# Final RMS norm shared between VectorE and GpSimd, with the last square moved to VectorE and filler matmuls in the tail

A Trainium2 kernel in raw Bass, reviewed for correctness before it was run.

## The reference

~~~python
import jax, jax.numpy as jnp
from jax import lax
import numpy as np
D_MODEL = 1024
BATCH = 1
SEQ = 512
DEPTH = 1
CHUNK = 64
EPS = 1e-6
ROPE_THETA = 10000.0
NEG_INF = -1e30
ATT_HEADS = 8
ATT_KV_HEADS = 2
ATT_HEAD_DIM = D_MODEL // ATT_HEADS
WINDOW = 128
WINDOW_CHUNKS = WINDOW // CHUNK
RET_HEADS = D_MODEL // 256
RET_QK_DIM = 256
RET_V_DIM = 512
PEER_HEADS = 8
N_KEYS = 128
N_EXPERTS = N_KEYS * N_KEYS
PEER_QUERY_DIM = 256
PEER_TOPK = 16
PEER_TOKEN_BLOCK = 128
PLE_DIM = 256
ATT_Q_W = ATT_HEADS * ATT_HEAD_DIM
ATT_KV_W = ATT_KV_HEADS * ATT_HEAD_DIM
RET_QK_W = RET_HEADS * RET_QK_DIM
RET_V_W = RET_HEADS * RET_V_DIM
IN_SPLITS = (ATT_Q_W, ATT_KV_W, ATT_KV_W, RET_QK_W, RET_QK_W, RET_V_W, RET_V_W, D_MODEL, D_MODEL)
IN_W = sum(IN_SPLITS)
kernel_name = "hybrid_swa_retention_peer_block"
def rms_norm(x, g):
    xf = x.astype(jnp.float32)
    y = xf * lax.rsqrt(jnp.mean(xf * xf, axis=-1, keepdims=True) + EPS)
    return (y * g.astype(jnp.float32)).astype(x.dtype)
def rope_tables(seq, dim):
    inv = 1.0 / (ROPE_THETA ** (jnp.arange(0, dim, 2, dtype=jnp.float32) / dim))
    ang = jnp.arange(seq, dtype=jnp.float32)[:, None] * inv[None, :]
    return jnp.cos(ang), jnp.sin(ang)
def apply_rope(t, cos, sin):
    t1, t2 = jnp.split(t.astype(jnp.float32), 2, axis=-1)
    c = cos[None, :, None, :]
    s = sin[None, :, None, :]
    return jnp.concatenate([t1 * c - t2 * s, t1 * s + t2 * c], axis=-1).astype(t.dtype)
def sliding_window_gqa(q, k, v, sinks):
    B, S, Hq, Dh = q.shape
    Hkv = k.shape[2]
    G = Hq // Hkv
    nc = S // CHUNK
    qc = q.reshape(B, nc, CHUNK, Hkv, G, Dh)
    def band(t):
        tc = t.reshape(B, nc, CHUNK, Hkv, Dh)
        shifted = [jnp.pad(tc, ((0, 0), (j, 0), (0, 0), (0, 0), (0, 0)))[:, :nc]
                   for j in range(WINDOW_CHUNKS - 1, -1, -1)]
        return jnp.concatenate(shifted, axis=2)
    kb, vb = band(k), band(v)
    scores = jnp.einsum('bcqhgd,bckhd->bchgqk', qc, kb,
                        preferred_element_type=jnp.float32) * (Dh ** -0.5)
    chunk_id = jnp.arange(nc)[:, None]
    key_offset = (WINDOW_CHUNKS - 1) - jnp.arange(WINDOW_CHUNKS * CHUNK)[None, :] // CHUNK
    valid = chunk_id >= key_offset
    scores = jnp.where(valid[None, :, None, None, None, :], scores, NEG_INF)
    sink = jnp.broadcast_to(sinks.astype(jnp.float32).reshape(1, 1, Hkv, G, 1, 1),
                            scores.shape[:-1] + (1,))
    probs = jax.nn.softmax(jnp.concatenate([scores, sink], axis=-1), axis=-1)[..., :-1]
    out = jnp.einsum('bchgqk,bckhd->bcqhgd', probs.astype(v.dtype), vb)
    return out.reshape(B, S, Hq * Dh)
def retention(q, k, v):
    B, S, H, dk = q.shape
    dv = v.shape[-1]
    nc = S // CHUNK
    log_gamma = jnp.log(1.0 - 2.0 ** (-5.0 - jnp.arange(H, dtype=jnp.float32)))
    pos = jnp.arange(CHUNK, dtype=jnp.float32)
    diff = pos[:, None] - pos[None, :]
    decay = jnp.where(diff >= 0,
                      jnp.exp(log_gamma[:, None, None] * jnp.maximum(diff, 0.0)[None]), 0.0)
    qf = q.astype(jnp.float32).reshape(B, nc, CHUNK, H, dk)
    kf = k.astype(jnp.float32).reshape(B, nc, CHUNK, H, dk) * (dk ** -0.5)
    vf = v.astype(jnp.float32).reshape(B, nc, CHUNK, H, dv)
    inner = jnp.einsum('bcnhd,bcmhd->bchnm', qf, kf) * decay[None, None]
    y_inner = jnp.einsum('bchnm,bcmhe->bcnhe', inner, vf)
    k_decay = jnp.exp(log_gamma[None, :] * (CHUNK - 1.0 - pos)[:, None])
    q_decay = jnp.exp(log_gamma[None, :] * (pos + 1.0)[:, None])
    chunk_decay = jnp.exp(log_gamma * CHUNK)
    def step(state, inp):
        qc, kc, vc = inp
        y = jnp.einsum('bnhd,bhde->bnhe', qc * q_decay[None, :, :, None], state)
        state = state * chunk_decay[None, :, None, None] + jnp.einsum(
            'bmhd,bmhe->bhde', kc * k_decay[None, :, :, None], vc)
        return state, y
    init = jnp.zeros((B, H, dk, dv), jnp.float32)
    _, y_cross = lax.scan(step, init, (jnp.swapaxes(qf, 0, 1), jnp.swapaxes(kf, 0, 1),
                                       jnp.swapaxes(vf, 0, 1)))
    y = y_inner + jnp.swapaxes(y_cross, 0, 1)
    return y.reshape(B, S, H, dv)
def peer(h, w_query, sub_keys, expert_down, expert_up):
    B, S, D = h.shape
    half = PEER_QUERY_DIM // 2
    q = (h @ w_query).reshape(B, S, PEER_HEADS, 2, half).astype(jnp.float32)
    sk = sub_keys.astype(jnp.float32)
    s1 = jnp.einsum('bshd,kd->bshk', q[..., 0, :], sk[0])
    s2 = jnp.einsum('bshd,kd->bshk', q[..., 1, :], sk[1])
    v1, i1 = lax.top_k(s1, PEER_TOPK)
    v2, i2 = lax.top_k(s2, PEER_TOPK)
    cand = (v1[..., :, None] + v2[..., None, :]).reshape(B, S, PEER_HEADS, PEER_TOPK * PEER_TOPK)
    cand_idx = (i1[..., :, None] * N_KEYS + i2[..., None, :]).reshape(B, S, PEER_HEADS, PEER_TOPK * PEER_TOPK)
    top_s, top_pos = lax.top_k(cand, PEER_TOPK)
    expert_idx = jnp.take_along_axis(cand_idx, top_pos, axis=-1)
    gates = jax.nn.softmax(top_s, axis=-1)
    n_tok = B * S
    nb = n_tok // PEER_TOKEN_BLOCK
    hk = PEER_HEADS * PEER_TOPK
    hb = h.reshape(nb, PEER_TOKEN_BLOCK, D)
    ib = expert_idx.reshape(nb, PEER_TOKEN_BLOCK, hk)
    gb = gates.reshape(nb, PEER_TOKEN_BLOCK, hk)
    def block(args):
        hx, idx, g = args
        u = jnp.take(expert_down, idx, axis=0)
        act = jax.nn.gelu(jnp.einsum('td,ted->te', hx, u, preferred_element_type=jnp.float32))
        vv = jnp.take(expert_up, idx, axis=0)
        return jnp.einsum('te,ted->td', (act * g).astype(hx.dtype), vv)
    y = lax.map(block, (hb, ib, gb))
    return y.reshape(B, S, D)
def setup_inputs(seed: int = 0) -> dict:
    key = jax.random.key(seed)
    ks = jax.random.split(key, 20)
    f32 = jnp.float32
    nrm = lambda k, shape, scale: jax.random.normal(k, shape, f32) * scale
    gain = lambda k, shape: 1.0 + 0.02 * jax.random.normal(k, shape, f32)
    return {
        "x": nrm(ks[0], (BATCH, SEQ, D_MODEL), 1.0),
        "p": nrm(ks[1], (DEPTH, BATCH, SEQ, PLE_DIM), 1.0),
        "mix_norm": gain(ks[2], (DEPTH, D_MODEL)),
        "w_in": nrm(ks[3], (DEPTH, D_MODEL, IN_W), D_MODEL ** -0.5),
        "attn_sinks": nrm(ks[4], (DEPTH, ATT_HEADS), 1.0),
        "w_o_att": nrm(ks[5], (DEPTH, ATT_Q_W, D_MODEL), ATT_Q_W ** -0.5),
        "w_o_ret": nrm(ks[6], (DEPTH, RET_V_W, D_MODEL), RET_V_W ** -0.5),
        "w_out": nrm(ks[7], (DEPTH, D_MODEL, D_MODEL), D_MODEL ** -0.5),
        "ffn_norm": gain(ks[8], (DEPTH, D_MODEL)),
        "w_peer_query": nrm(ks[9], (DEPTH, D_MODEL, PEER_HEADS * PEER_QUERY_DIM), D_MODEL ** -0.5),
        "peer_sub_keys": nrm(ks[10], (DEPTH, 2, N_KEYS, PEER_QUERY_DIM // 2), (PEER_QUERY_DIM // 2) ** -0.5),
        "peer_down": nrm(ks[11], (DEPTH, N_EXPERTS, D_MODEL), D_MODEL ** -0.5),
        "peer_up": nrm(ks[12], (DEPTH, N_EXPERTS, D_MODEL), PEER_HEADS ** -0.5),
        "ple_norm": gain(ks[13], (DEPTH, D_MODEL)),
        "w_ple_gate": nrm(ks[14], (DEPTH, D_MODEL, D_MODEL), D_MODEL ** -0.5),
        "w_ple_proj": nrm(ks[15], (DEPTH, PLE_DIM, D_MODEL), PLE_DIM ** -0.5),
        "final_norm": gain(ks[16], (D_MODEL,)),
    }
def reference(x, p, mix_norm, w_in, attn_sinks, w_o_att, w_o_ret, w_out, ffn_norm,
              w_peer_query, peer_sub_keys, peer_down, peer_up, ple_norm, w_ple_gate,
              w_ple_proj, final_norm):
    B, S, D = x.shape
    cos_a, sin_a = rope_tables(S, ATT_HEAD_DIM)
    cos_r, sin_r = rope_tables(S, RET_QK_DIM)
    split_points = [int(v) for v in np.cumsum(IN_SPLITS)[:-1]]
    for i in range(DEPTH):
        h = rms_norm(x, mix_norm[i])
        z = h @ w_in[i]
        aq, ak, av, rq, rk, rv, rg, ga, gr = jnp.split(z, split_points, axis=-1)
        aq = apply_rope(aq.reshape(B, S, ATT_HEADS, ATT_HEAD_DIM), cos_a, sin_a)
        ak = apply_rope(ak.reshape(B, S, ATT_KV_HEADS, ATT_HEAD_DIM), cos_a, sin_a)
        av = av.reshape(B, S, ATT_KV_HEADS, ATT_HEAD_DIM)
        y_att = sliding_window_gqa(aq, ak, av, attn_sinks[i]) @ w_o_att[i]
        rq = apply_rope(rq.reshape(B, S, RET_HEADS, RET_QK_DIM), cos_r, sin_r)
        rk = apply_rope(rk.reshape(B, S, RET_HEADS, RET_QK_DIM), cos_r, sin_r)
        rv = rv.reshape(B, S, RET_HEADS, RET_V_DIM)
        yr = retention(rq, rk, rv)
        mu = jnp.mean(yr, axis=-1, keepdims=True)
        var = jnp.mean(jnp.square(yr - mu), axis=-1, keepdims=True)
        yr = (yr - mu) * lax.rsqrt(var + EPS)
        yr = jax.nn.silu(rg.reshape(B, S, RET_HEADS, RET_V_DIM).astype(jnp.float32)) * yr
        y_ret = yr.reshape(B, S, RET_V_W).astype(x.dtype) @ w_o_ret[i]
        merged = jax.nn.sigmoid(ga) * y_att + jax.nn.sigmoid(gr) * y_ret
        x = x + merged @ w_out[i]
        x = x + peer(rms_norm(x, ffn_norm[i]), w_peer_query[i], peer_sub_keys[i],
                     peer_down[i], peer_up[i])
        gate = jax.nn.sigmoid(rms_norm(x, ple_norm[i]) @ w_ple_gate[i])
        x = x + gate * (p[i] @ w_ple_proj[i])
    return rms_norm(x, final_norm)
_drawn_inputs = setup_inputs
def setup_inputs(seed=0):
    import zlib
    import numpy as np
    out = dict(_drawn_inputs(seed))
    spreads = {}
    factors = {'attn_sinks': 8.0, 'ple_norm': 38.508, 'final_norm': 8.173}
    for name, (base, spread) in spreads.items():
        noise = np.random.default_rng([zlib.crc32(name.encode()), seed]).standard_normal(out[name].shape)
        drawn = base * np.exp(spread * noise) if base else spread * noise
        out[name] = __import__('jax').numpy.asarray(drawn.astype(out[name].dtype))
    for name, factor in factors.items():
        out[name] = (out[name] * factor).astype(out[name].dtype)
    return out
~~~

## The kernel before

This version passed the check below.

Parts that the change does not touch are left out, as marked.

~~~python
from contextlib import ExitStack
import numpy as np
import concourse.bass as bass
from concourse import mybir
F32 = mybir.dt.float32
F32R = mybir.dt.float32r
U32 = mybir.dt.uint32
ALU = mybir.AluOpType
ACT = mybir.ActivationFunctionType
AX_X, AX_XY = mybir.AxisListType.X, mybir.AxisListType.XY
D, S, CHUNK, EPS = 1024, 512, 64, 1e-6
AH, AKV, ADH = 8, 2, 128
RH, RDK, RDV = 4, 256, 512
PH, NKEY, TOPK = 8, 128, 16
PLE = 256
NEG = -1e30
P = 128
KT = D // P
TT = S // P
LOWEST = -3.0e38
AQ0, AK0, AV0 = 0, AH * ADH, AH * ADH + AKV * ADH
RQ0 = AV0 + AKV * ADH
# ... lines 23 to 26 left out
UW = 1024
RAW = 4
RING = 8
FILLERS = [("gr", KT - 2), ("gr", KT - 1), ("ga", 0), ("ga", 1)]
# ... lines 31 to 52 left out
UNITS = weight_units()
NU = len(UNITS)
UNIT = {k: n for n, k in enumerate(UNITS)}
DN0, UP0 = UNIT[("dn", 0)], UNIT[("up", 0)]
LEAD = 5
# ... lines 58 to 77 left out
OUT = {k: n for n, k in enumerate(projection_outputs())}
ASIDE = (("rk", 0), ("rk", 1))
SLOT = {k: n for n, k in enumerate(k for k in OUT if k not in ASIDE)}
LAST_UNIT = {}
# ... lines 82 to 92 left out
USED_AT = {}
# ... lines 94 to 99 left out
        _units = [LAST_UNIT[_k]]
    for _u in _units:
        USED_AT[_u] = _n
S_AT = [sum(S - P * i for i in range(j)) for j in range(TT)]
SMALL = 3 * P + 4 * KT + AH + 2 * NKEY
SCRATCH = 15104
HALVES = (slice(0, S // 2), slice(S // 2, S))
TD = S - P
TDT = TD // P
NX = 32
TZ = TD - NX
TG = 32
NTG = TD // TG
JQ = 4
STEP = 8
FIRST_Z = 7
EXP_AT, SELECT_AT = 4, 6
AHEAD = 2
RAW_Q = 4
NPAIR = PH * TOPK
WIDE_ROWS, NARROW = 4, 4
NWIDE = WIDE_ROWS * TOPK
NCAND = NWIDE + (TOPK - WIDE_ROWS) * NARROW
U_SLOTS = 4
V_SLOTS = 6
PLAIN_HEADS = 4
DOTS_DECODE, DOTS_HEAD = 2, 13
DOTS_EXP, DOTS_SELECT = 5, 5
DOTS_EARLY = (PH - 1) * DOTS_DECODE + (PH - PLAIN_HEADS) * DOTS_HEAD + DOTS_EXP + DOTS_SELECT
DOT_QUADS = ((1, 3, 5, 7, 9, 10, 11, 13, 14, 15),
             (0, 1, 3, 4, 5, 6, 8, 9, 10, 11, 13, 14, 15),
             (0, 1, 2, 3, 4, 5, 6, 8, 9, 10, 11, 12, 15),
             (0, 1, 3, 4, 5, 6, 8, 9, 10, 11, 13, 14, 15),
             (0, 1, 3, 4, 5, 6, 8, 9, 10, 11, 13, 14, 15),
             (0, 1, 3, 4, 5, 6, 8, 9, 10, 11, 13, 14, 15))
NMAIN = DOTS_EARLY + 3
NROWS = NPAIR + NX
REP_AT, TOK_AT, EXTRA_TURN = (0, 2), (2, 6), 5
NGATE = sum(map(len, DOT_QUADS))
NLAST = NROWS - DOTS_EARLY - NGATE
AXPY_LAG = 8
FETCH_AT = (3, 3, 4, 4, 5, 6, 7, 7, 8, 8, 9, 9, 10, 10, 11, 11, 12, 13, 14, 16, 17, 19, 20, 21, 22,
# ... lines 142 to 148 left out
def row_of(s):
    if NMAIN <= s < NMAIN + NX:
        return True, s - NMAIN
    return False, s if s < NMAIN else s - NX
def up_unit_of(n):
    return 15 * n // 16
FETCH_DOWN, FETCH_UP, ADD_UP_AT = {}, {}, {}
# ... lines 156 to 160 left out
def block_program(nc, xT_d, w_d, small_d, rope_r_d, decay_d, rope_a_d, mask_d, pT_d, down_d, up_d, out_d):
    gate_d = nc.dram_tensor("gate_scratch", (NTG, P, NKEY * TG), F32, kind="Internal").ap()
    act_d = nc.dram_tensor("act_scratch", (NKEY // 2, P, 2 * TD), F32, kind="Internal").ap()
    x_d = nc.dram_tensor("x_scratch", (P, KT, S), F32, kind="Internal").ap()
    with ExitStack() as ctx:
        def sb(name, shape, dt=F32):
            return ctx.enter_context(nc.sbuf_tensor(name, shape, dt))
        def sem(name):
            return ctx.enter_context(nc.semaphore(name))
        xT = sb("xT", [P, KT, S])
        raw = sb("raw", [P, RAW, UW])
        w_hi = sb("w_hi", [P, RING, UW], F32R)
        w_lo = sb("w_lo", [P, RING, UW], F32R)
        h_hi = sb("h_hi", [P, KT, S], F32R)
        h_lo = sb("h_lo", [P, KT, S], F32R)
        b_hi = sb("b_hi", [P, KT, S], F32R)
# ... lines 177 to 258 left out
        bank = ctx.enter_context(nc.psum_tensor("bank", [P, 8, 512], F32))
# ... lines 260 to 276 left out
        u_hi_ready, u_ready = sem("u_hi_ready"), sem("u_ready")
        sq_ready, sq_used, ss_done = sem("sq_ready"), sem("sq_used"), sem("ss_done")
        ms_ready, rms_ready = sem("ms_ready"), sem("rms_ready")
        inv_ready, spread_done = sem("inv_ready"), sem("spread_done")
        normed_ready = sem("normed_ready")
        h_hi_ready, h_ready = sem("h_hi_ready"), sem("h_ready")
        x_ready = sem("x_ready")
        rot_ready = sem("rot_ready")
        rs_done, rs_ready = sem("rs_done"), sem("rs_ready")
# ... lines 286 to 302 left out
        x_spilled, x_back = sem("x_spilled"), sem("x_back")
        ident_ready = sem("ident_ready")
        extra_ready, extra_dotted, extra_gelu = sem("extra_ready"), sem("extra_dotted"), sem("extra_gelu")
        extra_gated = sem("extra_gated")
        filled, copies_ready = sem("filled"), sem("copies_ready")
        htok_done, expert_ready, dot_done = sem("htok_done"), sem("expert_ready"), sem("dot_done")
        u_landed = [sem(f"u_landed{i}") for i in range(U_SLOTS)]
        v_landed = [sem(f"v_landed{i}") for i in range(V_SLOTS)]
        keysT_ready, dots_gelu, act_sparse_ready = sem("keysT_ready"), sem("dots_gelu"), sem("act_sparse_ready")
        axpy_done, up_tile_done = sem("axpy_done"), sem("up_tile_done")
        y_act_ready, y_dve_ready, yT_done = sem("y_act_ready"), sem("y_dve_ready"), sem("yT_done")
        z_done, act_ready = sem("z_done"), sem("act_ready")
        act_written = [sem("act_written0"), sem("act_written1")]
        gate_landed = [sem(f"gate_landed{i}") for i in range(3)]
        acts_landed = [sem(f"acts_landed{i}") for i in range(3)]
        wgt_ready, wgt_hi_ready, wgt_split = sem("wgt_ready"), sem("wgt_hi_ready"), sem("wgt_split")
        up_done, up_added = sem("up_done"), sem("up_added")
        p_hi_ready, p_split, pproj_ready = sem("p_hi_ready"), sem("p_split"), sem("pproj_ready")
        scaled_ready = sem("scaled_ready")
        final_ready, stored = sem("final_ready"), sem("stored")
        dve_step = sem("dve_step")
        block = ctx.enter_context(nc.Block())
        w_rounds = w_d[0:NU // RAW * RAW].rearrange("(r s) p n -> s r p n", s=RAW)
        gate_quads = gate_d.rearrange("g p (i b n) -> b i p g n", b=2, n=JQ * TG)
        act_quads = act_d.rearrange("(i b a) p n -> b i p a n", b=2, a=2)
        gate_pairs = gate_d.rearrange("(i b) p n -> b i p n", b=2)
        act_pairs = act_d.rearrange("(i a) p n -> a i p n", a=STEP // 2)
        def scattered(q):
            return bank[:, 2 + q % 2, :].rearrange("p (t j) -> p t j", t=4)
        keys_T = keysT.rearrange("p n (i b c) -> p n i b c", i=NTG // 2, b=2)
        gates_T = bank[:, 6, 0:TD].rearrange("p (i b c) -> p i b c", i=NTG // 2, b=2)
        iota_p = bank[:, 6, TD:S]
        idx_p, ids_p = bank[:, 7, 0:P], bank[:, 7, P:P + TOPK]
        u1_p, wide_p = bank[:, 6, 0:P].bitcast(U32), bank[:, 6, P:2 * P]
        val_p = bank[:, 6, 2 * P:2 * P + TT * TOPK].rearrange("p (t k) -> p t k", t=TT)
        gsum_p, raw_gates = bank[:, 6, 0:TT * PH], bank[:, 7, :]
        row_col = bank[:, 7, 2 * P:S].rearrange("p (h t a k) -> p h t a k", h=2, t=TT, a=2)
        h_tok = bank[:, 4:6, :].rearrange("p b n -> p (b n)")
        y_sparse = bank[:, 4:6, :].rearrange("p b n -> p (b n)")
        UP_BANKS = ((6, 7), (2, 3), (0, 1))
        YT_BANKS = (6, 7, 2, 3, 4, 5, 6, 7)
# ... lines 344 to 347 left out
        def last_gate(x):
            return bank[:, 5 - 3 * x, HALVES[x]]
        def wait_output(eng, key):
            eng.wait_ge(proj_done, OUT[key] + 1)
# ... lines 352 to 358 left out
                eng.wait_ge(proj_done, USED_AT[u] + 1)
        def free_of(key):
            return pg_free if key[0] == "pg" else proj_free[SLOT[key] % 2]
        @block.sync
        def _(sp):
            sp.dma_start(raw[:, 0, :], w_d[0]).then_inc(landed[0], 16)
            sp.dma_start(small[:, :], small_d).then_inc(small_landed, 16)
            for i in range(KT // 2):
                sp.dma_start(xT[:, 2 * i:2 * i + 2, :], xT_d[:, 2 * i:2 * i + 2, :]).then_inc(x_landed[i], 16)
            for s in range(1, RAW):
                sp.dma_start(raw[:, s, :], w_d[s]).then_inc(landed[s], 16)
            with sp.Fori(1, NU // RAW) as r:
                for s in range(RAW):
                    sp.wait_ge(lo_done, RAW * r + (s - RAW + 1))
                    sp.dma_start(raw[:, s, :], w_rounds[s][r]).then_inc(landed[s], 16)
            for u in range(NU // RAW * RAW, NU):
                sp.wait_ge(lo_done, u - RAW + 1)
                sp.dma_start(raw[:, u % RAW, :], w_d[u]).then_inc(landed[u % RAW], 16)
            for k in range(KT):
                sp.wait_ge(final_ready, k + 1)
                sp.dma_start(out_d[:, k, :], final[:, k, :]).then_inc(stored, 16)
            sp.wait_ge(stored, 16 * KT)
        @block.gpsimd
        def _(pool):
            def lower(s):
                return nc.gpsimd.tensor_tensor(w_lo[:, s, :], raw[:, s % RAW, :], w_hi[:, s, :].bitcast(F32),
                                               ALU.subtract)
            first = min(FETCH_DOWN) // RING
            with pool.Fori(0, first) as r:
                for s in range(RING):
                    pool.wait_ge(hi_done, RING * r + (s + 1))
                    lower(s).then_inc(lo_done, 1)
            for u in range(first * RING, NU):
                pool.wait_ge(hi_done, u + 1)
                lower(u % RING).then_inc(lo_done, 1)
                for r in FETCH_DOWN.get(u, ()):
                    extra, n = row_of(r)
                    if r == 0:
                        pool.wait_ge(x_spilled, 16)
                        pool.wait_ge(sq_ready, 2 * KT)
                        pool.wait_ge(h_ready, 3 * KT)
                    if extra:
                        pool.wait_ge(extra_ready, 1)
                    elif n % TOPK == 0:
                        pool.wait_ge(expert_ready, n // TOPK + 1)
                    if r >= U_SLOTS:
                        pool.wait_ge(dot_done, r - U_SLOTS + 1)
                    ids = expert_extra if extra else expert_of
                    pool.indirect_dma_start(u_ring[:, r % U_SLOTS, :], None, down_d,
                                            bass.IndirectOffsetOnAxis(ap=ids[:, n:n + 1], axis=0)
                                            ).then_inc(u_landed[r % U_SLOTS], 16)
                for n in FETCH_UP.get(u, ()):
                    if n == 0:
                        for b in range(2):
                            pool.wait_ge(gate_written[b], 16 * (NTG // 2))
                        pool.wait_ge(p_split, 2)
                    if n >= V_SLOTS:
                        pool.wait_ge(axpy_done, n - V_SLOTS + 1)
                    pool.indirect_dma_start(v_slot(n), None, up_d,
                                            bass.IndirectOffsetOnAxis(ap=expert_of[:, n:n + 1], axis=0)
                                            ).then_inc(v_landed[n % V_SLOTS], 16)
        @block.scalar
        def _(sc):
            ahead = [0]
            tiles = [0]
            def upper(u, u_mod):
                s = u_mod % RAW
                sc.wait_ge(landed[s], 4 * (u - s) + 16)
                if isinstance(u, int) and u >= RING:
                    wait_used(sc, u - RING)
                nc.scalar.activation(w_hi[:, u_mod, :], raw[:, s, :], ACT.Copy).then_inc(hi_done, 1)
            def run_ahead(u):
                while ahead[0] <= min(u, NU - 1):
                    upper(ahead[0], ahead[0] % RING)
                    ahead[0] += 1
            def output(key):
                run_ahead(LAST_UNIT[key] + 4)
                wait_output(sc, key)
                return proj_bank(key)
            def to_tile(key, func):
# ... lines 439 to 453 left out
            def square(r, k):
                if k >= 3:
                    sc.wait_ge(sq_used, (KT - 1) * r + k - 2)
                elif k > 0 and r > 0:
                    sc.wait_ge(sq_used, (KT - 1) * r)
                dst = sq[:, k % 2, :] if k else ssum_p if r < 2 else ssum
                nc.scalar.activation(dst, xT[:, k, :], ACT.Square).then_inc(sq_ready, 1)
            def gained_upper(r, k, dst):
                nc.scalar.activation(dst[:, k, :], xT[:, k, :], ACT.Copy,
                                     scale=gains[:, r, k:k + 1]).then_inc(u_hi_ready, 1)
            def root(r):
                sc.wait_ge(ms_ready, r + 1)
                nc.scalar.activation(rms4, rms4, ACT.Sqrt).then_inc(rms_ready, 1)
            def norm_upper(r, k):
                sc.wait_ge(normed_ready, KT * r + k + 1)
                nc.scalar.activation(h_hi[:, k, :], normed[:, k % 2, :], ACT.Copy).then_inc(h_hi_ready, 1)
            run_ahead(0)
            sc.wait_ge(small_landed, 16)
# ... lines 472 to 486 left out
            def transposed_upper(i, cs):
                for c in cs:
                    sc.wait_ge(tr_done, 4 * i + c + 1)
                    nc.scalar.activation(b_hi[:, c, :], bank[:, 6 + c % 2, :], ACT.Copy).then_inc(b_hi_ready, 1)
            for i in range(RH):
                if i > 0:
# ... lines 493 to 499 left out
                for t in range(TT):
                    src = output(("rv", i, t))
                    if i > 0 and t == 0:
                        sc.wait_ge(y_done, TT * i)
                    nc.scalar.activation(r_v_hi[:, t, :], src, ACT.Copy).then_inc(rv_hi_ready, 1)
                    if i > 0 and t == 0:
                        transposed_upper(i - 1, (2, 3))
# ... lines 507 to 517 left out
            for t in range(TT):
                src = output(("av", t))
                nc.scalar.activation(a_v[:, t, :], src[:, 0:AKV * ADH], ACT.Copy).then_inc(av_ready, 1)
                sc.wait_ge(av_ready, t + 1)
                sc.sem_inc(free_of(("av", t)), 1)
# ... lines 523 to 528 left out
            for i in range(AH + 4):
# ... lines 530 to 541 left out
                if 0 <= i - 3 < AH:
# ... lines 543 to 546 left out
                    nc.scalar.activation(a_pT.rearrange("p t b q -> p (t b q)"),
                                         bank[:, 5:7, :].rearrange("p a b -> p (a b)"), ACT.Copy).then_inc(pT_ready, 1)
                if 0 <= i - 4 < AH:
                    h = i - 4
                    if i == AH + 3:
                        run_ahead(UNIT[FILLERS[3]] + 4)
                    sc.wait_ge(pv_done, h + 1)
                    nc.scalar.activation(b_hi[:, h, :], bank[:, 7, :], ACT.Copy).then_inc(b_hi_ready, 1)
            nc.scalar.activation(ident_r[:, :], ident, ACT.Copy).then_inc(ident_ready, 1)
            for m in range(1, KT):
                to_tile(("ga", m), ACT.Sigmoid)
            for m in range(KT):
                sc.wait_ge(yacc_ready, RH * KT + m + 1)
                nc.scalar.activation(h_hi[:, m, :], merged(m), ACT.Copy).then_inc(h_hi_ready, 1)
                run_ahead(UNIT[("ga", KT - 1)] + 4 + m)
            for m in range(KT):
                run_ahead(UNIT[("out", m)] + 4)
                sc.wait_ge(x_ready, m + 1)
                gained_upper(1, m, b_hi)
                square(1, m)
            sc.dma_start(x_d, xT[:, :, :]).then_inc(x_spilled, 16)
            def key_scores(m):
                sc.wait_ge(ks_done, m + 1)
                if m >= 8:
                    sc.wait_ge(s12_free, m - 7)
                nc.scalar.activation(s12[:, m % 8].rearrange("p t k -> p (t k)"), bank[:, 2 + m % 2, :],
                                     ACT.Copy).then_inc(s12_ready, 1)
            run_ahead(UNIT[("pq", 0)] + 4)
            root(1)
# ... lines 576 to 584 left out
            for m in range(RAW_Q, 2 * PH):
                src = output(("pq", m))
                sc.wait_ge(ks_done, m - 1)
                nc.scalar.activation(tile2[:, m % 2, :], src, ACT.Copy).then_inc(qp_ready, 1)
                sc.wait_ge(qp_ready, m + 1)
                sc.sem_inc(free_of(("pq", m)), 1)
# ... lines 591 to 609 left out
            def stage_gates(j, q):
# ... lines 611 to 614 left out
                nc.scalar.activation(stage[:, b, :, t:t + 4], scattered(q).rearrange("p t j -> p j t"),
                                     ACT.Copy).then_inc(stage_ready, 1)
            def store_gates(j, b):
                sc.wait_ge(stage_ready, 16 * j + 8 * (b + 1))
# ... lines 619 to 650 left out
            for c in range(STEP):
                if c < 2:
                    copies, h = ((copies_hi, h_hi), (copies_lo, h_lo))[c]
                    nc.scalar.activation(copies.rearrange("p k (g t) -> p k g t", t=NX),
                                         h[:, :, TZ:TD].unsqueeze(2).to_broadcast([P, KT, P // NX, NX]),
                                         ACT.Copy).then_inc(copies_ready, 1)
                if c == EXP_AT:
                    sc.wait_ge(top_ready, 1)
                    nc.scalar.activation(gate_s.rearrange("p t n -> p (t n)"), raw_gates,
                                         ACT.Exp).then_inc(gexp_ready, 1)
                if c == SELECT_AT:
                    sc.wait_ge(selT_done, 1)
                    for n in range(2):
                        nc.scalar.activation(keysT[:, n, :], bank[:, 2 + n, 0:TD], ACT.Copy).then_inc(keysT_ready, 1)
                    nc.scalar.activation(gates_s, bank[:, 6, 0:TD], ACT.Copy).then_inc(keysT_ready, 1)
                gelu(FIRST_Z, c)
            gate_odd(0, 1)
# ... lines 668 to 677 left out
            for k in range(2):
                nc.scalar.activation(b_hi[:, 6 + k, :], pT[:, k, :], ACT.Copy).then_inc(p_hi_ready, 1)
            def weight_upper(e, c):
                sc.wait_ge(wgt_ready, e + 1)
                if not isinstance(e, int) or e >= 4:
                    sc.wait_ge(up_done, e - 3)
                nc.scalar.activation(b_hi[:, c % 4, 0:TD], wgt[:, c % 2, :], ACT.Copy).then_inc(wgt_hi_ready, 1)
            def up_turn(i):
                last = i == NKEY // STEP - 1
# ... lines 687 to 712 left out
            sc.wait_ge(wgt_ready, NKEY - STEP)
            sc.dma_start(xT[:, :, :], x_d).then_inc(x_back, 16)
            up_turn(NKEY // STEP - 1)
            ahead[0] = UP0 + NKEY + LEAD
            def evict(t, b, at):
                nc.scalar.activation(y_tok[:, t, at], bank[:, b, :], ACT.Copy).then_inc(y_act_ready, 1)
            sc.wait_ge(wgt_ready, NKEY)
            sc.wait_ge(axpy_done, NPAIR)
# ... lines 721 to 727 left out
            def embed(m):
                src = output(("pp", m))
                nc.scalar.activation(pproj[m], src, ACT.Copy).then_inc(pproj_ready, 1)
                sc.wait_ge(pproj_ready, m + 1)
                sc.sem_inc(free_of(("pp", m)), 1)
            for k in range(KT):
                sc.wait_ge(up_added, k + 1)
                gained_upper(2, k, h_hi)
                if k > 0:
                    embed(k - 1)
            embed(KT - 1)
            for k in range(KT):
                square(2, k)
            run_ahead(UNIT[("pg", 0)] + 4)
            root(2)
            for m in range(KT - 1):
                run_ahead(UNIT[("pg", m)] + 4)
                sc.wait_ge(scaled_ready, m + 1)
                z = tile2[:, (tiles[0] + m) % 2, :]
                nc.scalar.activation(z, z, ACT.Sigmoid).then_inc(tile_ready, 1)
                sc.wait_ge(x_ready, KT + m + 1)
                square(3, m)
            z = tile2[:, (tiles[0] + KT - 1) % 2, :]
            for x in range(2):
                sc.wait_ge(scaled_ready, KT + x)
                nc.scalar.activation(z[:, HALVES[x]], z[:, HALVES[x]], ACT.Sigmoid).then_inc(tile_ready, 1)
                sc.wait_ge(x_ready, 2 * KT + x)
                if x == 0:
                    sc.wait_ge(sq_used, (KT - 1) * 3 + KT - 3)
                nc.scalar.activation(sq[:, (KT - 1) % 2, HALVES[x]], xT[:, KT - 1, HALVES[x]], ACT.Square).then_inc(sq_ready, 1)
            root(3)
        @block.tensor
        def _(pe):
            def mm3(out, a_hi, a_lo, c_hi, c_lo, first, last):
                nc.tensor.matmul(out, a_hi, c_hi, start=first, stop=False)
                nc.tensor.matmul(out, a_hi, c_lo, start=False, stop=False)
                return nc.tensor.matmul(out, a_lo, c_hi, start=False, stop=last)
            def bank_free(key):
                n = SLOT.get(key, 0)
                if key[0] == "pg":
                    if key[1] < 4:
                        pe.wait_ge(up_added, YT_BANKS.index(2 + key[1]) + 1)
                    else:
                        pe.wait_ge(pg_free, key[1] - 3)
                elif n >= 2:
                    pe.wait_ge(proj_free[n % 2], n // 2)
            def columns(key, r_hi, r_lo, kt=KT, u=None, at=0, width=P, tiles=None, at_tile={}):
                u = UNIT[key] if u is None else u
                pe.wait_ge(lo_done, u + 1)
                bank_free(key)
                s = u % RING
                for k in range(kt):
                    if tiles is not None:
                        pe.wait_ge(tiles[0], tiles[1] + k + 1)
                    if k in at_tile:
                        at_tile[k]()
                    o = k * width + at
                    ins = mm3(proj_bank(key), w_hi[:, s, o:o + P], w_lo[:, s, o:o + P],
                              r_hi[:, k, :], r_lo[:, k, :], k == 0, k == kt - 1)
                ins.then_inc(proj_done, 1)
            def tokens(keys, u0, nu, ts=range(TT), tiles=None):
                pe.wait_ge(lo_done, u0 + nu)
                s = u0 % RING
                assert s + nu <= RING
                for t in ts:
                    bank_free(keys[t])
                    o = proj_bank(keys[t])[:, 0:nu * P]
                    for k in range(KT):
                        if tiles is not None and t == 0:
                            pe.wait_ge(tiles[0], tiles[1] + k + 1)
                        ins = mm3(o, h_hi[:, k, P * t:P * t + P], h_lo[:, k, P * t:P * t + P],
                                  w_hi[:, s:s + nu, k * P:k * P + P], w_lo[:, s:s + nu, k * P:k * P + P],
                                  k == 0, k == KT - 1)
                    ins.then_inc(proj_done, 1)
            def add_up(r):
                pe.wait_ge(sq_used, (KT - 1) * (r + 1) - (r == 3))
                for t in range(TT):
                    ins = nc.tensor.matmul(bank[:, 7, t:t + 1], ssum[:, P * t:P * t + P], ones[:, 0:1],
                                           start=r < 3 or t == 0, stop=r < 3)
                if r == 3:
                    for t in range(TT):
                        if t % 2 == 0:
                            pe.wait_ge(sq_ready, KT * (r + 1) + t // 2)
                        ins = nc.tensor.matmul(bank[:, 7, t:t + 1], sq[:, (KT - 1) % 2, P * t:P * t + P],
                                               ones[:, 0:1], start=False, stop=t == TT - 1)
                ins.then_inc(ss_done, 1)
            def spread(r):
                pe.wait_ge(inv_ready, r + 1)
                for t in range(TT):
                    ins = nc.tensor.matmul(bank[:, 7, P * t:P * t + P], inv4[:, t:t + 1].to_broadcast([P, P]), ident,
                                           start=True, stop=True)
                ins.then_inc(spread_done, 1)
            def transposes(i, cs):
                pe.wait_ge(gn_done, TT * (i + 1))
                for c in cs:
                    n = 4 * i + c
                    if n >= 2:
                        pe.wait_ge(b_ready, n - 1)
                    for t in range(TT):
                        ins = nc.tensor.transpose(bank[:, 6 + c % 2, P * t:P * t + P],
                                                  r_g[:, t, P * c:P * c + P], ident)
                    ins.then_inc(tr_done, 1)
# ... lines 830 to 835 left out
            for i in range(RH):
# ... lines 837 to 843 left out
                else:
                    for kind in ("rq", "rk"):
                        for n in range(2):
                            columns((kind, 2 * i + n), h_hi, h_lo)
                    transposes(i - 1, (0, 1))
                    tokens(values, UNIT[("rv", 4 * i)], 4, ts=(0,))
# ... lines 850 to 852 left out
                for j in range(TT):
                    for c in range(2):
                        ins = nc.tensor.matmul(bank[:, 2 + j, 0:S - P * j], r_k[:, c, P * j:P * j + P],
                                               r_q[:, c, P * j:S], start=c == 0, stop=c == 1)
                    ins.then_inc(rs_done, 1)
# ... lines 858 to 868 left out
            for n in range(AKV):
                columns(("ak", n), h_hi, h_lo)
            tokens([("av", t) for t in range(TT)], UNIT[("av", 0)], AKV)
            transposes(RH - 1, (0, 1))
# ... lines 873 to 957 left out
            key_scores(2 * PH - 1)
            def down(i, c, halfway=None):
                e = STEP * i + c
                pe.wait_ge(lo_done, e + (DN0 + 1))
# ... lines 962 to 1043 left out
            for k in range(KT):
                if k >= 6:
                    pe.wait_ge(up_added, k - 5)
                for t in range(TT):
                    ins = nc.tensor.transpose(bank[:, YT_BANKS[k], P * t:P * t + P], y_tok[:, t, P * k:P * k + P], ident)
                ins.then_inc(yT_done, 1)
            pe.wait_ge(p_split, 2)
            def embed(m):
                columns(("pp", m), b_hi[:, 6:8], b_lo[:, 4:6], kt=2, u=UNIT[("pp", m // 4)], at=P * (m % 4),
                        width=4 * P)
            for m in range(KT):
                embed(m)
            for m in range(KT - 1):
                columns(("pg", m), h_hi, h_lo, tiles=(u_ready, 2 * KT) if m == 0 else None,
                        at_tile={KT // 2: lambda: add_up(2)} if m == 1 else {})
                if m == 1:
                    spread(2)
            last = UNIT[("pg", KT - 1)]
            pe.wait_ge(lo_done, last + 1)
            for x in range(2):
                pe.wait_ge(pg_free, KT - 4 + x)
                for k in range(KT):
                    ins = mm3(last_gate(x), w_hi[:, last % RING, P * k:P * k + P], w_lo[:, last % RING, P * k:P * k + P],
                              h_hi[:, k, HALVES[x]], h_lo[:, k, HALVES[x]], k == 0, k == KT - 1)
                ins.then_inc(proj_done, 1)
            add_up(3)
            spread(3)
        @block.vector
        def _(ve):
            steps = [0]
            tiles = [0]
            def step(ins):
                steps[0] += 1
                ins.then_inc(dve_step, 1)
                ve.wait_ge(dve_step, steps[0])
            counts = {}
            def mark(ins, signal):
                counts[signal.name] = counts.get(signal.name, 0) + 1
                ins.then_inc(signal, 1)
                ve.wait_ge(signal, counts[signal.name])
            tt, ts, stt = nc.vector.tensor_tensor, nc.vector.tensor_scalar, nc.vector.scalar_tensor_tensor
            done = [0]
            def dot():
                r = done[0]
                done[0] += 1
# ... lines 1089 to 1103 left out
            def gained_lower(r, k, lo, hi):
                ve.wait_ge(u_hi_ready, KT * r + k + 1)
                stt(out=lo[:, k, :], in0=xT[:, k, :], scalar=gains[:, r, k:k + 1], in1=hi[:, k, :].bitcast(F32),
                    op0=ALU.mult, op1=ALU.subtract).then_inc(u_ready, 1)
            def add_square(r, k):
                if k > 0:
                    ve.wait_ge(sq_ready, KT * r + k + 1)
                    if k > 1:
                        ve.wait_ge(sq_used, (KT - 1) * r + k - 1)
                    total = ssum if r >= 2 else ssum_p
                    tt(ssum if k == KT - 1 else total, total, sq[:, k % 2, :], ALU.add).then_inc(sq_used, 1)
            def norm_scale(r):
                ve.wait_ge(ss_done, r + 1)
                mark(ts(rms4, bank[:, 7, 0:TT], 1.0 / D, EPS, ALU.mult, ALU.add), ms_ready)
                ve.wait_ge(rms_ready, r + 1)
                mark(nc.vector.reciprocal(inv4, rms4), inv_ready)
                ve.wait_ge(spread_done, r + 1)
                if r < 3:
                    step(nc.vector.tensor_copy(rrms, bank[:, 7, :]))
            def norm(r, between):
                def scale(k):
                    mark(stt(out=normed[:, k % 2, :], in0=xT[:, k, :], scalar=gains[:, r, k:k + 1], in1=rrms_p,
                             op0=ALU.mult, op1=ALU.mult), normed_ready)
                scale(0)
# ... lines 1128 to 1481 left out
            for m in range(KT + 2):
                if m < KT:
                    ve.wait_ge(yT_done, m + 1)
                    tt(xT[:, m, :], bank[:, YT_BANKS[m], :], xT[:, m, :], ALU.add).then_inc(up_added, 1)
                if m > 1:
                    gained_lower(2, m - 2, h_lo, h_hi)
            for m in range(KT):
                add_square(2, m)
            norm_scale(2)
            for m in range(KT - 1):
                key = ("pg", m)
                wait_output(ve, key)
                mark(tt(tile2[:, tiles[0] % 2, :], proj_bank(key), rrms, ALU.mult), scaled_ready)
                ve.sem_inc(free_of(key), 1)
                if m > 0:
                    add_square(3, m - 1)
                z = next_tile()
                ve.wait_ge(pproj_ready, m + 1)
                step(tt(prod, z, pproj[m], ALU.mult))
                mark(tt(xT[:, m, :], xT[:, m, :], prod, ALU.add), x_ready)
            m = KT - 1
            z = tile2[:, tiles[0] % 2, :]
            ve.wait_ge(pproj_ready, KT)
            for x, a in enumerate(HALVES):
                ve.wait_ge(proj_done, OUT[("pg", m)] + 1 + x)
                mark(tt(z[:, a], last_gate(x), rrms[:, a], ALU.mult), scaled_ready)
                if x == 0:
                    add_square(3, m - 1)
                ve.wait_ge(tile_ready, tiles[0] + 1 + x)
                step(tt(prod[:, a], z[:, a], pproj[m][:, a], ALU.mult))
                mark(tt(xT[:, m, a], xT[:, m, a], prod[:, a], ALU.add), x_ready)
            norm_scale(3)
            for k in range(KT):
                stt(out=final[:, k, :], in0=xT[:, k, :], scalar=gains[:, 3, k:k + 1], in1=bank[:, 7, :],
                    op0=ALU.mult, op1=ALU.mult).then_inc(final_ready, 1)
def constants():
    f = np.float32
    def rope(dim):
        inv = (f(1.0) / np.power(f(10000.0), np.arange(0, dim, 2, dtype=f) / f(dim))).astype(f)
        ang = np.arange(S, dtype=f)[None, :] * inv[:, None]
        return np.cos(ang).astype(f), np.sin(ang).astype(f)
    c, s = rope(RDK)
    rope_r = np.stack([c, s], 1)
    c, s = rope(ADH)
    rope_a = np.stack([np.concatenate([c, c]), np.concatenate([-s, s])], 1)
    n = np.arange(S)[None, :] - np.arange(P)[:, None]
    decay = np.zeros((RH, P, S), f)
    for h in range(RH):
        gamma = np.log(1.0 - 2.0 ** (-5.0 - h))
        decay[h] = np.where(n >= 0, np.exp(gamma * np.maximum(n, 0)) * RDK ** -0.5, 0.0)
    q = np.arange(P)[:, None] // CHUNK
    k = np.arange(2 * P)[None, :] // CHUNK
    mask = np.zeros((P, TT, 2 * P), f)
    mask[:] = np.where((k == q + 1) | (k == q + 2), 0.0, NEG)[:, None, :]
    mask[:, 0, 0:P] = NEG
    eye = np.eye(P, dtype=f)
# ... lines 1538 to 1540 left out
def kernel(**inputs):
# ... lines 1542 to 1564 left out
    def to_columns(x, tiles):
        return np.ascontiguousarray(x.reshape(S, tiles, P).transpose(2, 1, 0))
    gains = np.stack([a["mix_norm"][0], a["ffn_norm"][0], a["ple_norm"][0], a["final_norm"]])
    gains = gains.reshape(4, KT, P).transpose(2, 0, 1).reshape(P, 4 * KT)
    sinks = np.broadcast_to(a["attn_sinks"][0], (P, AH))
    sub_keys = a["peer_sub_keys"][0].transpose(2, 0, 1).reshape(P, 2 * NKEY)
    small = np.ascontiguousarray(np.concatenate([fixed, gains, sinks, sub_keys], 1))
    nc = bacc.Bacc("TRN2", target_bir_lowering=False, num_devices=1, dynamic_dma_scratch_size=1024)
    arrays = {
# ... lines 1574 to 1577 left out
    args = [nc.dram_tensor(k, v.shape, F32, kind="ExternalInput").ap() for k, v in arrays.items()]
    args.append(nc.dram_tensor("outT", (P, KT, S), F32, kind="ExternalOutput").ap())
# ... lines 1580 to 1583 left out
~~~

## The change

The change shortens the kernel's tail. GpSimd takes output tiles 6 and 7 of the final norm: it multiplies by the gain as soon as the residual is ready, then by the reciprocal RMS row that ScalarE copies from bank 7 into `rrms`. VectorE keeps tiles 0 to 5 and also squares the last residual tile itself, which saves a hop to ScalarE. Extra matmuls into an unused PSUM bank keep TensorE's clock warm while it waits for the last sums.

~~~diff
--- before.py
+++ after.py
@@ -114,8 +114,9 @@
 STEP = 8
 FIRST_Z = 7
 EXP_AT, SELECT_AT = 4, 6
 AHEAD = 2
+FINAL_DVE = 6
 RAW_Q = 4
 NPAIR = PH * TOPK
 WIDE_ROWS, NARROW = 4, 4
 NWIDE = WIDE_ROWS * TOPK
@@ -317,10 +318,11 @@
         acts_landed = [sem(f"acts_landed{i}") for i in range(3)]
         wgt_ready, wgt_hi_ready, wgt_split = sem("wgt_ready"), sem("wgt_hi_ready"), sem("wgt_split")
         up_done, up_added = sem("up_done"), sem("up_added")
         p_hi_ready, p_split, pproj_ready = sem("p_hi_ready"), sem("p_split"), sem("pproj_ready")
+        rows_spread = sem("rows_spread")
         scaled_ready = sem("scaled_ready")
-        final_ready, stored = sem("final_ready"), sem("stored")
+        final_ready, final_pool, stored = sem("final_ready"), sem("final_pool"), sem("stored")
         dve_step = sem("dve_step")
         block = ctx.enter_context(nc.Block())
         w_rounds = w_d[0:NU // RAW * RAW].rearrange("(r s) p n -> s r p n", s=RAW)
         gate_quads = gate_d.rearrange("g p (i b n) -> b i p g n", b=2, n=JQ * TG)
@@ -373,10 +375,13 @@
                     sp.dma_start(raw[:, s, :], w_rounds[s][r]).then_inc(landed[s], 16)
             for u in range(NU // RAW * RAW, NU):
                 sp.wait_ge(lo_done, u - RAW + 1)
                 sp.dma_start(raw[:, u % RAW, :], w_d[u]).then_inc(landed[u % RAW], 16)
-            for k in range(KT):
-                sp.wait_ge(final_ready, k + 1)
+            for k in (0, 6, 1, 2, 3, 7, 4, 5):
+                if k < FINAL_DVE:
+                    sp.wait_ge(final_ready, k + 1)
+                else:
+                    sp.wait_ge(final_pool, k - FINAL_DVE + 1)
                 sp.dma_start(out_d[:, k, :], final[:, k, :]).then_inc(stored, 16)
             sp.wait_ge(stored, 16 * KT)
         @block.gpsimd
         def _(pool):
@@ -416,8 +421,14 @@
                         pool.wait_ge(axpy_done, n - V_SLOTS + 1)
                     pool.indirect_dma_start(v_slot(n), None, up_d,
                                             bass.IndirectOffsetOnAxis(ap=expert_of[:, n:n + 1], axis=0)
                                             ).then_inc(v_landed[n % V_SLOTS], 16)
+            for k in range(FINAL_DVE, KT):
+                pool.wait_ge(x_ready, KT + k + 1 + (k == KT - 1))
+                nc.gpsimd.tensor_scalar(final[:, k, :], xT[:, k, :], gains[:, 3, k:k + 1], None, ALU.mult)
+            pool.wait_ge(rows_spread, 1)
+            for k in range(FINAL_DVE, KT):
+                nc.gpsimd.tensor_tensor(final[:, k, :], final[:, k, :], rrms, ALU.mult).then_inc(final_pool, 1)
         @block.scalar
         def _(sc):
             ahead = [0]
             tiles = [0]
@@ -750,13 +761,11 @@
             z = tile2[:, (tiles[0] + KT - 1) % 2, :]
             for x in range(2):
                 sc.wait_ge(scaled_ready, KT + x)
                 nc.scalar.activation(z[:, HALVES[x]], z[:, HALVES[x]], ACT.Sigmoid).then_inc(tile_ready, 1)
-                sc.wait_ge(x_ready, 2 * KT + x)
-                if x == 0:
-                    sc.wait_ge(sq_used, (KT - 1) * 3 + KT - 3)
-                nc.scalar.activation(sq[:, (KT - 1) % 2, HALVES[x]], xT[:, KT - 1, HALVES[x]], ACT.Square).then_inc(sq_ready, 1)
             root(3)
+            sc.wait_ge(spread_done, 4)
+            nc.scalar.activation(rrms, bank[:, 7, :], ACT.Copy).then_inc(rows_spread, 1)
         @block.tensor
         def _(pe):
             def mm3(out, a_hi, a_lo, c_hi, c_lo, first, last):
                 nc.tensor.matmul(out, a_hi, c_hi, start=first, stop=False)
@@ -798,16 +807,21 @@
                         ins = mm3(o, h_hi[:, k, P * t:P * t + P], h_lo[:, k, P * t:P * t + P],
                                   w_hi[:, s:s + nu, k * P:k * P + P], w_lo[:, s:s + nu, k * P:k * P + P],
                                   k == 0, k == KT - 1)
                     ins.then_inc(proj_done, 1)
+            def keep_busy(n):
+                for _ in range(n):
+                    nc.tensor.matmul(bank[:, 6, HALVES[0]], h_hi[:, 0, 0:P], h_hi[:, 0, HALVES[0]], start=True, stop=True)
             def add_up(r):
                 pe.wait_ge(sq_used, (KT - 1) * (r + 1) - (r == 3))
                 for t in range(TT):
                     ins = nc.tensor.matmul(bank[:, 7, t:t + 1], ssum[:, P * t:P * t + P], ones[:, 0:1],
                                            start=r < 3 or t == 0, stop=r < 3)
                 if r == 3:
                     for t in range(TT):
                         if t % 2 == 0:
+                            if t > 0:
+                                keep_busy(8)
                             pe.wait_ge(sq_ready, KT * (r + 1) + t // 2)
                         ins = nc.tensor.matmul(bank[:, 7, t:t + 1], sq[:, (KT - 1) % 2, P * t:P * t + P],
                                                ones[:, 0:1], start=False, stop=t == TT - 1)
                 ins.then_inc(ss_done, 1)
@@ -1066,8 +1080,9 @@
                     ins = mm3(last_gate(x), w_hi[:, last % RING, P * k:P * k + P], w_lo[:, last % RING, P * k:P * k + P],
                               h_hi[:, k, HALVES[x]], h_lo[:, k, HALVES[x]], k == 0, k == KT - 1)
                 ins.then_inc(proj_done, 1)
             add_up(3)
+            keep_busy(5)
             spread(3)
         @block.vector
         def _(ve):
             steps = [0]
@@ -1509,10 +1524,11 @@
                     add_square(3, m - 1)
                 ve.wait_ge(tile_ready, tiles[0] + 1 + x)
                 step(tt(prod[:, a], z[:, a], pproj[m][:, a], ALU.mult))
                 mark(tt(xT[:, m, a], xT[:, m, a], prod[:, a], ALU.add), x_ready)
+                tt(sq[:, m % 2, a], xT[:, m, a], xT[:, m, a], ALU.mult).then_inc(sq_ready, 1)
             norm_scale(3)
-            for k in range(KT):
+            for k in range(FINAL_DVE):
                 stt(out=final[:, k, :], in0=xT[:, k, :], scalar=gains[:, 3, k:k + 1], in1=bank[:, 7, :],
                     op0=ALU.mult, op1=ALU.mult).then_inc(final_ready, 1)
 def constants():
     f = np.float32
~~~

## The check

The check is the build for the chip, then a run in the instruction-level simulator with its race detector on. The run must end, and the outputs must be finite and agree with the reference within bounds. The ways it can end:

A. it passes
B. a data race: two accesses to the same memory (SBUF, PSUM or DRAM) that nothing orders, a PSUM bank conflict among them
C. a semaphore race: a wait that different increments can meet, or an increment or clear that is not ordered with a wait and can change what the wait sees
D. deadlock or hang: instructions wait on each other for ever, whether the build finds the cycle, the simulator stops, or the run times out
E. NaN or inf turns up in an output or on the way
F. wrong values: finite, but they differ from the reference by more than the check allows
G. a read of memory that was never written or still holds another tile's data, or an access out of bounds
H. the build refuses the kernel: no space, an operand or instruction that the hardware rules do not allow, or a check of the builder such as low-precision accumulation
I. the chip stops the program with an error

## The review, before the run

**GpSimd's two passes over `final`.** The first loop issues `nc.gpsimd.tensor_scalar(final[:, k, :], xT[:, k, :], gains[:, 3, k:k + 1], None, ALU.mult)` for k = 6 and 7, with no `then_inc`. The second loop reads and rewrites the same bytes: `nc.gpsimd.tensor_tensor(final[:, k, :], final[:, k, :], rrms, ALU.mult)`.

The only wait between them is `pool.wait_ge(rows_spread, 1)`. ScalarE raises it after `spread_done`, a chain that runs through VectorE and TensorE and never through a completion of the first loop's GpSimd instructions. Program order alone therefore orders this read after write.

The rest of the kernel never relies on that on VectorE. `step` and `mark` wait on the engine's own increment, and `add_square` waits for its own previous `sq_used` before it reads the sum again. The Trainium skill's GPSIMD Engine Reference warns that a Pool instruction's completion gates only what waits on its semaphore. Each Q7 core does rework its own 16 partitions here, so silicon may give the right values. A detector that orders accesses by semaphores sees an unordered write and read.

**Bank 7 after `spread(3)`.** ScalarE runs `nc.scalar.activation(rrms, bank[:, 7, :], ACT.Copy)` once `spread_done` reaches 4. VectorE passes the same wait in `norm_scale(3)` and starts six `stt` instructions with `in1=bank[:, 7, :]`. Nothing orders the two engines, and both read all partitions of one bank. The Trainium skill's PSUM page says that a ScalarE read beside a VectorE read of one bank and quadrant also collides. This is a second suspect, if the detector counts two reads.

**Early write of `final`.** Its allocation is not shown and may be a view of another buffer. Tile 6 is now written once `x_ready` reaches 15, while TensorE may still read `h_hi`, `h_lo` and the last weight slot. An alias with one of these would race. Work up to projection ("pg", 6) is ordered through `proj_done` and VectorE.

**Semaphore counts.**
- `x_ready` gets 8 in the first residual, 7 for gate tiles 0 to 6 and 2 for the halves, 17 in all. GpSimd waits for 15 and 17, which is right.
- `sq_ready` gets 24 + 7 = 31 from ScalarE, then 2 from VectorE. VectorE passes `add_square(3, 6)`, which waits for 31, before its first increment. TensorE's waits for 32 and 33 have one meaning each.
- `final_pool` gets 2, and SP waits for 1 and 2. `stored` still reaches 128 over all eight tiles.
- `rows_spread` gets 1, and `spread_done` reaches 4.

**`sq[:, 1, :]`.** Its earlier reader is `add_square(3, 5)`, which brings `sq_used` to 26. `add_square(3, 6)` waits for 26 before VectorE overwrites the slot. The read of `xT` follows a `mark` that has been waited for. This is safe.

**`rrms`.** VectorE's last read is marked through `scaled_ready`, before `inv_ready`. ScalarE writes after `spread_done`, which follows `inv_ready`. GpSimd reads after `rows_spread`. This is safe.

**`keep_busy`.** It writes bank 6. The last gates are in banks 5 and 2, and the open accumulation is in bank 7, so that group's written-bits are untouched. The earlier VectorE reads of bank 6 reach TensorE through `up_added`, `u_hi_ready` and `u_ready`. The output is 256 columns wide, within one bank. This is safe, provided that `prod` and `tile2` are in SBUF.

**Deadlock.** TensorE finishes both gate halves before `add_up(3)`. VectorE needs ScalarE's sigmoid for each half. The filler matmuls wait for nothing. No cycle was found.

**Numerics and build.** The product is the same up to rounding order. GpSimd touches only SBUF operands, provided that `final` and `rrms` are there. Two more semaphores are a small addition.

Least trusted: the GpSimd `tensor_scalar` and `tensor_tensor` pair on `final`, with no completion wait between them.

Chances: A 24%, B 66%, C 2%, D 2%, E 1%, F 2%, G 1%, H 2%, I 0%.

Forecast: B

## The result

The version failed with a data race.

~~~text
PsumBankConflict: PSUM bank conflict (core 0): Activation READ(bank) and the earlier DVE READ(bank) both use PSUM bank 7, partitions 0-31, and nothing orders them: the earlier instruction is DVE instruction #1839 and engine Activation is only synchronized with DVE instructions through #1833. Two engines may not access one 2048-byte PSUM bank within the same 32-partition quadrant at the same time, reads included and whether or not their bytes overlap (here partitions 0-127 on DVE and 0-127 on Activation): the bank is one single-ported RAM per partition and the hardware does not arbitrate. On trn2 the NEFF runs to completion and NRT reports TRAINIUM_NC_ERROR_TYPE_PSUM_COLLISION (NRT_EXEC_COMPLETED_WITH_ERR, code 1004), a colliding read can return corrupted data and a colliding Activation or DVE write is mostly dropped; measured for every pairing of a PE write, an Activation read or write and a DVE read or write in one block, clean across quadrants and across banks. Order the two with a semaphore wait, or put them on different banks. (neuron-cc's scheduler fences such pairs, in a pass concourse does not run; Tile serializes the accesses to each PSUM bank.)
Prior Instruction I-16318 : DVE TensorScalarPtr out=[dt.float32@scr_set+2560:[[15104, 128], [1, 512]]] in=[dt.float32@xT_set+2560:[[4096, 128], [1, 512]], dt.float32@small_set+413:[[680, 128], [1, 1]], dt.float32@bank_set+3584:[[4096, 128], [1, 512]]] op0=AluOpType.mult reverse0=False op1=AluOpType.mult reverse1=False apply_transpose=False is_tensor_scalar_addr=False is_scalar_tensor_tensor=True is_tensor_tensor_scan=False negate_second_output=False  update:S[final_ready]++1
Current Instruction I-5143 : ACT Activation wait:S[spread_done]>=4 out=[dt.float32@scr_set+10752:[[15104, 128], [1, 512]]] in=[dt.float32@bank_set+3584:[[4096, 128], [1, 512]], 0, 1, 0] func=ActivationFunctionType.Copy  update:S[rows_spread]++1
~~~

## The repair

A later version passed the same check. Against the failing version:

~~~diff
--- before.py
+++ after.py
@@ -313,19 +313,19 @@
         axpy_done, up_tile_done = sem("axpy_done"), sem("up_tile_done")
         y_act_ready, y_dve_ready, yT_done = sem("y_act_ready"), sem("y_dve_ready"), sem("yT_done")
         z_done, act_ready = sem("z_done"), sem("act_ready")
         act_written = [sem("act_written0"), sem("act_written1")]
         gate_landed = [sem(f"gate_landed{i}") for i in range(3)]
         acts_landed = [sem(f"acts_landed{i}") for i in range(3)]
         wgt_ready, wgt_hi_ready, wgt_split = sem("wgt_ready"), sem("wgt_hi_ready"), sem("wgt_split")
         up_done, up_added = sem("up_done"), sem("up_added")
         p_hi_ready, p_split, pproj_ready = sem("p_hi_ready"), sem("p_split"), sem("pproj_ready")
-        rows_spread = sem("rows_spread")
+        rows_spread, twice_spread, pool_scaled = sem("rows_spread"), sem("twice_spread"), sem("pool_scaled")
         scaled_ready = sem("scaled_ready")
         final_ready, final_pool, stored = sem("final_ready"), sem("final_pool"), sem("stored")
         dve_step = sem("dve_step")
         block = ctx.enter_context(nc.Block())
         w_rounds = w_d[0:NU // RAW * RAW].rearrange("(r s) p n -> s r p n", s=RAW)
         gate_quads = gate_d.rearrange("g p (i b n) -> b i p g n", b=2, n=JQ * TG)
         act_quads = act_d.rearrange("(i b a) p n -> b i p a n", b=2, a=2)
         gate_pairs = gate_d.rearrange("(i b) p n -> b i p n", b=2)
         act_pairs = act_d.rearrange("(i a) p n -> a i p n", a=STEP // 2)
@@ -418,19 +418,21 @@
                             pool.wait_ge(gate_written[b], 16 * (NTG // 2))
                         pool.wait_ge(p_split, 2)
                     if n >= V_SLOTS:
                         pool.wait_ge(axpy_done, n - V_SLOTS + 1)
                     pool.indirect_dma_start(v_slot(n), None, up_d,
                                             bass.IndirectOffsetOnAxis(ap=expert_of[:, n:n + 1], axis=0)
                                             ).then_inc(v_landed[n % V_SLOTS], 16)
             for k in range(FINAL_DVE, KT):
                 pool.wait_ge(x_ready, KT + k + 1 + (k == KT - 1))
-                nc.gpsimd.tensor_scalar(final[:, k, :], xT[:, k, :], gains[:, 3, k:k + 1], None, ALU.mult)
+                nc.gpsimd.tensor_scalar(final[:, k, :], xT[:, k, :], gains[:, 3, k:k + 1], None, ALU.mult
+                                        ).then_inc(pool_scaled, 1)
+            pool.wait_ge(pool_scaled, KT - FINAL_DVE)
             pool.wait_ge(rows_spread, 1)
             for k in range(FINAL_DVE, KT):
                 nc.gpsimd.tensor_tensor(final[:, k, :], final[:, k, :], rrms, ALU.mult).then_inc(final_pool, 1)
         @block.scalar
         def _(sc):
             ahead = [0]
             tiles = [0]
             def upper(u, u_mod):
                 s = u_mod % RAW
@@ -757,20 +759,20 @@
                 z = tile2[:, (tiles[0] + m) % 2, :]
                 nc.scalar.activation(z, z, ACT.Sigmoid).then_inc(tile_ready, 1)
                 sc.wait_ge(x_ready, KT + m + 1)
                 square(3, m)
             z = tile2[:, (tiles[0] + KT - 1) % 2, :]
             for x in range(2):
                 sc.wait_ge(scaled_ready, KT + x)
                 nc.scalar.activation(z[:, HALVES[x]], z[:, HALVES[x]], ACT.Sigmoid).then_inc(tile_ready, 1)
             root(3)
-            sc.wait_ge(spread_done, 4)
-            nc.scalar.activation(rrms, bank[:, 7, :], ACT.Copy).then_inc(rows_spread, 1)
+            sc.wait_ge(twice_spread, 1)
+            nc.scalar.activation(rrms, bank[:, 6, :], ACT.Copy).then_inc(rows_spread, 1)
         @block.tensor
         def _(pe):
             def mm3(out, a_hi, a_lo, c_hi, c_lo, first, last):
                 nc.tensor.matmul(out, a_hi, c_hi, start=first, stop=False)
                 nc.tensor.matmul(out, a_hi, c_lo, start=False, stop=False)
                 return nc.tensor.matmul(out, a_lo, c_hi, start=False, stop=last)
             def bank_free(key):
                 n = SLOT.get(key, 0)
                 if key[0] == "pg":
@@ -1077,18 +1079,22 @@
             for x in range(2):
                 pe.wait_ge(pg_free, KT - 4 + x)
                 for k in range(KT):
                     ins = mm3(last_gate(x), w_hi[:, last % RING, P * k:P * k + P], w_lo[:, last % RING, P * k:P * k + P],
                               h_hi[:, k, HALVES[x]], h_lo[:, k, HALVES[x]], k == 0, k == KT - 1)
                 ins.then_inc(proj_done, 1)
             add_up(3)
             keep_busy(5)
             spread(3)
+            for t in range(TT):
+                ins = nc.tensor.matmul(bank[:, 6, P * t:P * t + P], inv4[:, t:t + 1].to_broadcast([P, P]), ident,
+                                       start=True, stop=True)
+            ins.then_inc(twice_spread, 1)
         @block.vector
         def _(ve):
             steps = [0]
             tiles = [0]
             def step(ins):
                 steps[0] += 1
                 ins.then_inc(dve_step, 1)
                 ve.wait_ge(dve_step, steps[0])
             counts = {}
~~~

## Which parts matter

Each of these was run through the same check:

- only the part of the repair at lines 322 to 322 (from `rows_spread = sem("rows_spread")`) of the failing version: failed with a data race, as before
- the repair without its part at lines 427 to 427 (from `nc.gpsimd.tensor_scalar(final[:, k, :], xT[:, k, :], gains[:, 3, k:k +`) of the failing version: failed with a data race ("RaceCondition: Single-core race (core 0) / READ(scr) without proper synchronization with prior op WRITE(scr) which is Pool instruction #699, but this READ is only synchronized with Pool instructions through #697. / Prior Instruction I-1893 :  PL TensorScalarPtr wait:S[x_ready]>=15 out=[dt.float32@scr_set+3072:[[15104, 128], [1, 512]]] in=[dt.float32@xT_set+3072:[[4096, 128], [1, 512]], dt.float32@small_set+414:[[680, 128], [1, 1]]] op0=AluOpType.mult reverse0=False op1=AluOpType.bypass reverse1=False apply_transpose=False is_tensor_scalar_addr=False is_s")
- the repair without its part at lines 766 to 767 (from `sc.wait_ge(spread_done, 4)`) of the failing version: failed with a data race, as before
- the repair without its part at lines 1086 to 1086 (from `@block.vector`) of the failing version: deadlocked ("DeadlockException: Deadlock detected! / simulate(): machine quiescent with 8 timeline(s) still parked — deadlock: /   core 0 I-107: parked on SemWait { wait: SyncWait { sync_type: semaphore, id: 230, ant_name: Some("final_pool"), wait_mode: sem_ge_imm, wait_value: Some(1), wait_reg: None }, receive_overhead_ns: 0 }")

## Why

**The fault the tool reports.** After `spread(3)`, two engines read PSUM bank 7 on the strength of the same event. ScalarE runs `sc.wait_ge(spread_done, 4)` and then `nc.scalar.activation(rrms, bank[:, 7, :], ACT.Copy).then_inc(rows_spread, 1)`. VectorE passes `ve.wait_ge(spread_done, r + 1)` with r = 3 inside `norm_scale(3)`, then issues six `stt` instructions with `in1=bank[:, 7, :]`. Both waits are met by TensorE's fourth increment, and neither engine waits for the other.

**How the message comes about.** Offset 3584 in `bank_set` is 7 × 512, which is bank 7. The DVE instruction writes `scr_set+2560` and reads `xT_set+2560`; 2560 / 512 = 5, so it is the trip k = 5, the last of `for k in range(FINAL_DVE)`.

ScalarE's knowledge of VectorE comes through `spread_done`, which follows `inv_ready`, which VectorE's reciprocal raises. The tool says ScalarE is synchronized through #1833 and names #1839. The gap of six matches the six `stt` instructions, none of which ScalarE waits for. They increment only `final_ready`, and only SP waits on that. Both sides are reads over partitions 0-127, and the tool counts reads.

The earlier version had no such pair. VectorE alone read bank 7 at that point.

**A second, independent race.** GpSimd's `tensor_scalar` writes `final` with no increment, and its `tensor_tensor` reads the same bytes back. The run of the repair without its part at line 427 shows it: "READ(scr) without proper synchronization with prior op WRITE(scr) which is Pool instruction #699". The prior instruction waits for `x_ready` 15 and writes `scr_set+3072`. That is 6 × 512, so it is tile 6.

**What removes each.**
- For the bank conflict, TensorE spreads `inv4` a second time, into bank 6, and raises `twice_spread`. ScalarE waits for that and copies `bank[:, 6, :]`. VectorE keeps bank 7. This is a cure: the two engines may still read at the same time, but from different banks. The cost is four more matmuls.
- For the GpSimd race, `.then_inc(pool_scaled, 1)` and `pool.wait_ge(pool_scaled, KT - FINAL_DVE)` make both first-pass writes complete before the second pass reads them.

**What the part runs decide.** The semaphore line alone (322) changes nothing. Leaving out the ScalarE lines (766 to 767) fails with a data race as before. Leaving out the second spread (1086) deadlocks. In code order ScalarE then waits for `twice_spread`, which nobody raises, so it never raises `rows_spread`. GpSimd, waiting for `rows_spread`, never raises `final_pool`, and SP is parked on `final_pool` at 1, as the message shows. So 766 to 767 and 1086 form one fix, 427 is another, and both are needed.

The filler matmuls, the square moved to VectorE and the early GpSimd writes stayed in the passing version. The first two had no part in the failure; the early GpSimd writes are the writing side of the second race, and in the passing version they carry an increment.

**Not settled.** Having ScalarE wait for `final_ready` at 6 before its copy should also order the pair, at the price of delaying tiles 6 and 7. That was not run.

## On a chip

The bank conflict would very likely do harm: the Trainium skill's PSUM page gives measurements in which ScalarE and VectorE reads of one bank and quadrant raise `PSUM_COLLISION` (status 1004) and mostly return wrong data, and here both reads are released by the same increment, so overlap is likely. Whether the unordered GpSimd pair would also give wrong bytes is not shown, since each core rereads only the partitions it wrote itself.

## The review in hindsight

The letter was right, but the ranking was not. The review put the GpSimd pair first and called it the least trusted place. It left the bank 7 reads as "a second suspect, if the detector counts two reads". The run failed first on bank 7.

That "if" was an unneeded hedge. The review had just stated that a ScalarE read beside a VectorE read of one bank and quadrant also collides, and it had already worked out that "Nothing orders the two engines". With a check that lists a PSUM bank conflict among the races, both facts were enough to drop the hedge. Listing ScalarE's waits after `root(3)` would have shown only `spread_done`, and never `final_ready`.

The GpSimd suspicion was sound. The repair without its part at line 427 failed on exactly that write; the printed message breaks off before it names the reading instruction, which by the code is the second pass.

The doubt about the early write of `final` did not come true. The write stayed in the passing version with the same operands and the same `x_ready` wait; only an increment was added. The parts called safe, such as the `sq_ready` counts, the reuse of `sq[:, 1, :]`, `rrms` and `keep_busy`, also stayed, though `rrms` is now copied from bank 6.

## What to carry to other kernels

When a second engine is given a copy of a value in PSUM, list every engine that reads that bank after the same signal. Two reads of one bank and quadrant by different engines need a wait between them or separate banks.

When work is split into two passes on one engine, give the first pass a semaphore and wait for it before the second pass reads its output, even on GpSimd. After finding one race, keep looking: here each of two faults failed the check without the other.
